# A change to a kernel

A Trainium2 kernel in Tile. Each change is traced through the code before it is run; then its result is given, and at the end why.

## The inputs

From the reference program:

~~~python
D_MODEL = 1024
BATCH = 1
SEQ = 1024
DEPTH = 1
GRID_W = 64
CTX_LEN = 256
N_DIR = 2
RET_HEADS = 4
RET_DK = 128
RET_DV = 128
RET_WIDTH = RET_HEADS * RET_DV
RET_CHUNK = 128
RWKV_HEADS = 8
RWKV_N = 64
RWKV_WIDTH = RWKV_HEADS * RWKV_N
DECAY_LORA = 32
AAA_LORA = 32
GATE_LORA = 96
D_FF = 2816
N_MOD = 9
ROPE_BASE = 10000.0
NORM_EPS = 1e-6
RET_GN_EPS = 1e-5
RWKV_GN_EPS = 64e-5
IN_SPLITS = (RET_WIDTH, 2 * RET_WIDTH, 3 * RET_WIDTH, 4 * RET_WIDTH,
             4 * RET_WIDTH + RWKV_WIDTH, 4 * RET_WIDTH + 2 * RWKV_WIDTH, 4 * RET_WIDTH + 3 * RWKV_WIDTH,
             4 * RET_WIDTH + 3 * RWKV_WIDTH + D_MODEL)
IN_WIDTH = 4 * RET_WIDTH + 3 * RWKV_WIDTH + 2 * D_MODEL
kernel_name = 'hybrid_retention_rwkv7_macaron_dit'
_first_inputs = setup_inputs
_narrow_inputs = setup_inputs
~~~

The reference program's inputs, by name, type and shape:

~~~text
x: float32 [1, 1024, 1024]
c: float32 [1, 1024]
ctx: float32 [1, 256, 1024]
c_ctx: float32 [1024]
w_mod: float32 [1, 1024, 9216]
b_mod: float32 [1, 9216]
g_ffn1: float32 [1, 1024]
ffn1_w_gate: float32 [1, 1024, 2816]
ffn1_w_up: float32 [1, 1024, 2816]
ffn1_w_down: float32 [1, 2816, 1024]
g_mix: float32 [1, 1024]
w_in: float32 [1, 1024, 5632]
ret_decay_logit: float32 [1, 2, 4]
w_ret_o: float32 [1, 512, 1024]
rwkv_mu_rkv: float32 [1, 3, 512]
rwkv_mu_x: float32 [1, 3, 1024]
rwkv_w0: float32 [1, 2, 512]
rwkv_w1: float32 [1, 2, 1024, 32]
rwkv_w2: float32 [1, 2, 32, 512]
rwkv_a0: float32 [1, 2, 512]
rwkv_a1: float32 [1, 2, 1024, 32]
rwkv_a2: float32 [1, 2, 32, 512]
rwkv_g1: float32 [1, 1024, 96]
rwkv_g2: float32 [1, 96, 512]
rwkv_k_k: float32 [1, 512]
rwkv_k_a: float32 [1, 512]
rwkv_r_k: float32 [1, 8, 64]
rwkv_ln_w: float32 [1, 512]
rwkv_ln_b: float32 [1, 512]
w_rwkv_o: float32 [1, 512, 1024]
w_out: float32 [1, 1024, 1024]
g_ffn2: float32 [1, 1024]
ffn2_w_gate: float32 [1, 1024, 2816]
ffn2_w_up: float32 [1, 1024, 2816]
ffn2_w_down: float32 [1, 2816, 1024]
g_final: float32 [1024]
~~~

## The kernel

This version passes the check below. Parts that the changes do not touch are left out, as marked.

~~~python
import math
from contextlib import ExitStack
import numpy as np
import concourse.bass as bass
import concourse.tile as tile
from concourse import mybir
from concourse.masks import make_identity
from concourse._compat import with_exitstack
F32 = mybir.dt.float32
F32R = mybir.dt.float32r
AF = mybir.ActivationFunctionType
ALU = mybir.AluOpType
PSUM = bass.MemoryType.PSUM
P = 128
D = 1024
KT = 8
TL = 1024
TC = 256
T = TL + TC
DFF = 2816
NF = DFF // P
EPS = 1e-6
GROUPS = ((0, 512, 0), (512, 512, 0), (1024, 256, 1))
class Kern:
    def __init__(self, tc, a):
        self.tc, self.nc, self.a = tc, tc.nc, a
    def rsqrt(self, pool, x, n, tag):
        nc, rows = self.nc, x.shape[0]
        s = pool.tile([rows, n], F32, tag=tag + "s", name=tag + "s")
        nc.scalar.activation(s, x, AF.Sqrt)
        y = pool.tile([rows, n], F32, tag=tag + "y", name=tag + "y")
        nc.vector.reciprocal(out=y, in_=s)
        t = pool.tile([rows, n], F32, tag=tag + "t", name=tag + "t")
        nc.vector.tensor_tensor(out=t, in0=y, in1=y, op=ALU.mult)
        nc.vector.tensor_tensor(out=t, in0=t, in1=x, op=ALU.mult)
        nc.vector.tensor_scalar(out=t, in0=t, scalar1=-0.5, scalar2=1.5, op0=ALU.mult, op1=ALU.add)
        nc.vector.tensor_tensor(out=y, in0=y, in1=t, op=ALU.mult)
        return y
    def wpools(self, ctx, nraw, nsplit, parts=1, **k):
        self.wraw = ctx.enter_context(self.tc.tile_pool(name="wraw", bufs=nraw, **k))
        self.wspl = ctx.enter_context(self.tc.tile_pool(name="wspl", bufs=nsplit, **k))
        self.parts = parts
    def unit(self, src, shape=1):
        nc = self.nc
        hi = self.wspl.tile([P, 1024], F32R, tag="whi", name="whi")
        lo = self.wspl.tile([P, 1024], F32R, tag="wlo", name="wlo")
        n, k = 1024 // self.parts, shape // self.parts
        for i in range(self.parts):
            raw = self.wraw.tile([P, n], F32, tag="wraw", name="wraw")
# ... lines 50 to 57 left out
    def cols(self, w, c0):
        return self.unit(w[:, c0:c0 + P].rearrange("(k p) c -> p k c", p=P), KT)
    def mm3(self, ps, w, ws, x, xs, start, stop, full=None):
        mm = self.nc.tensor.matmul
        xs = (full, xs) if full else xs
        mm(ps, w[0][:, ws], x[0][xs], start=start, stop=False)
        mm(ps, w[0][:, ws], x[1][xs], start=False, stop=False)
        mm(ps, w[1][:, ws], x[0][xs], start=False, stop=stop)
    def proj(self, ps, w, u, n):
        for k in range(KT):
            self.mm3(ps, w, slice(k * P, (k + 1) * P), u, (slice(None), k, slice(0, n)), k == 0, k == KT - 1)
    def bcast_rows(self, r, nb, pp, tag="nps"):
        rb = pp.tile([P, 512], F32, tag=tag, name="nrb")[:, :nb * P]
        for j in range(nb):
            self.nc.tensor.matmul(rb[:, j * P:(j + 1) * P], r[:, j:j + 1].to_broadcast([P, P]), self.ident, start=True, stop=True)
        return rb
    def inv_rms(self, ssq, nb, pool):
        ms = pool.tile([P, 4], F32, tag="nms", name="nms")[:, :nb]
        self.nc.vector.tensor_scalar(out=ms, in0=ssq, scalar1=1.0 / D, scalar2=EPS, op0=ALU.mult, op1=ALU.add)
        return self.rsqrt(pool, ms, nb, "nr%d" % nb)
    def sum_squares(self, h, c0, n, pool, pp, tag="nps"):
        nc = self.nc
        acc = pool.tile([P, 512], F32, tag="nacc", name="nacc")[:, :n]
        for k in range(KT):
            sq = acc if k == 0 else pool.tile([P, 512], F32, tag="nsq", name="nsq", bufs=2)[:, :n]
# ... lines 83 to 86 left out
        ps = pp.tile([P, 512], F32, tag=tag, name="nps")
# ... lines 88 to 90 left out
    def norm_rows(self, h, c0, n, pool, pp, tag="nps"):
        nb = n // P
        return self.bcast_rows(self.inv_rms(self.sum_squares(h, c0, n, pool, pp, tag), nb, pool), nb, pp, tag)
    def modulate(self, h, u, c0, n, rb, sc, sh, pool, nt=4):
        nc = self.nc
        for k in range(KT):
            t = pool.tile([P, 512], F32, tag="nt", name="nt", bufs=nt)[:, :n]
# ... lines 98 to 106 left out
    def columns(self, names, pool, pp, eng, tag):
        nc = self.nc
        rows = sum(n for _, n in names)
        t = pool.tile([P, P], F32, tag="vrow", name="vrow", bufs=1)
        r = 0
        for nm, n in names:
# ... lines 113 to 117 left out
        ps = pp.tile([P, 512], F32, tag="tp", name="vps")
        nc.tensor.transpose(ps[:, :rows], t[:rows, :], self.ident[:rows, :rows])
        v = self.keep.tile([P, rows], F32, tag=tag, name=tag)
        nc.vector.tensor_copy(out=v, in_=ps[:, :rows])
        r = 0
        for nm, n in names:
            self.vec[nm] = v[:, r:r + n]
            r += n
    def mod_first(self, pool, pm, pp, between):
        nc = self.nc
        ps = [pm.tile([P, 512], F32, tag="modr%d" % j, name="modr%d" % j) for j in range(4)]
        for k in range(KT):
            between(k)
            for i in range(2):
                w = pool.tile([P, 1024], F32, tag="modw", name="modw", bufs=16)
# ... lines 133 to 135 left out
        rows = [pool.tile([P, 1024], F32, tag="modw", name="modrow", bufs=16)[:2] for i in range(2)]
# ... lines 137 to 142 left out
        pt = pp.tile([P, 512], F32, tag="tp", name="modt")
# ... lines 144 to 146 left out
    def mod_out(self, ch, ps, nv):
        nc = self.nc
        out = []
        for v in range(nv):
            o = self.keep.tile([P, 8], F32, tag="mod%d_%d" % (ch, v), name="mod%d_%d" % (ch, v))
            nc.vector.tensor_tensor(out=o, in0=ps[:, v:v + 2 * 8:2], in1=self.vec["b_mod"][:, ch * 8:(ch + 1) * 8], op=ALU.add)
            out.append(o)
        return out
    def mod_dve(self, ch, nv, pool, pp, tag):
        nc = self.nc
        st = {}
        def piece(hf):
            if hf == 0:
                st["ps"] = pp.tile([P, 512], F32, tag=tag, name="modps")
            ps = st["ps"]
            acc = [pool.tile([P, 512], F32, tag="macc%d" % v, name="macc%d" % v, bufs=1) for v in range(nv)]
            c0 = ch * D + hf * 512
            for k in range(KT):
                w = pool.tile([P, 512], F32, tag="modw", name="modw")
# ... lines 166 to 179 left out
    def scale_of(self, g, m, name):
        o = self.keep.tile([P, 8], F32, tag=name, name=name)
        self.nc.vector.scalar_tensor_tensor(out=o, in0=m, scalar=1.0, in1=g, op0=ALU.add, op1=ALU.mult)
        return o
    def ffn(self, ctx, u, h, groups, wg, wu, wd, gates, G, extra=(), done=None, cut=512, two=False, **where):
        nc, tc = self.nc, self.tc
        hp = ctx.enter_context(tc.tile_pool(name="hid", bufs=G + 1, **where))
        tp = ctx.enter_context(tc.tile_pool(name="hidt", bufs=2, **where))
        pg = ctx.enter_context(tc.tile_pool(name="psgu", bufs=4, space=PSUM))
        pd = ctx.enter_context(tc.tile_pool(name="psd", bufs=3, space=PSUM))
        self.pg, self.pd = pg, pd
        extra = list(extra)
        def hidden(g_, u_, grp):
            c0, n, v = grp
            psg = pg.tile([P, 512], F32, tag="gu", name="psg")[:, :n]
            self.proj(psg, g_, u[c0], n)
            psu = pg.tile([P, 512], F32, tag="gu", name="psu")[:, :n]
            self.proj(psu, u_, u[c0], n)
            s = tp.tile([P, 512], F32, tag="sg", name="sg")[:, :n]
            nc.scalar.activation(s, psg, AF.Silu)
            nc.vector.tensor_tensor(out=s, in0=s, in1=psu, op=ALU.mult)
            hh = hp.tile([P, n], F32R, tag="hh%d" % c0, name="hh")
            nc.scalar.activation(hh, s, AF.Copy)
            hl = hp.tile([P, n], F32R, tag="hl%d" % c0, name="hl")
            nc.vector.tensor_tensor(out=hl, in0=s, in1=hh.bitcast(F32), op=ALU.subtract)
            return hh, hl
        def down(fs, grp, o=0, w=None):
            c0, n, v = grp
            w = w or n
            for m in range(KT):
                ps = pd.tile([P, 512], F32, tag="psd", name="psd")[:, :w]
                for i, (wd_, hid) in enumerate(fs):
                    self.mm3(ps, wd_, slice(m * P, (m + 1) * P), hid, slice(o, o + w), i == 0, i == len(fs) - 1, full=slice(None))
                hs = h[:, m, c0 + o:c0 + o + w]
                nc.vector.scalar_tensor_tensor(out=hs, in0=ps, scalar=gates()[v][:, m:m + 1], in1=hs, op0=ALU.mult, op1=ALU.add)
# ... lines 215 to 232 left out
        after = []
        def finish(grp, fs):
            c0, n, v = grp
            for o in range(0, n, cut):
                w = min(cut, n - o)
                down(fs, grp, o, w)
                if done:
                    after.append(lambda t=c0 + o, w=w: done(t, w))
# ... lines 241 to 255 left out
    def start(self, ctx, h, u):
        nc, tc, a = self.nc, self.tc, self.a
        sp = ctx.enter_context(tc.tile_pool(name="s0", bufs=2, side="right"))
        sm = ctx.enter_context(tc.tile_pool(name="s0w", bufs=1))
        pp = ctx.enter_context(tc.tile_pool(name="s0p", bufs=2, space=PSUM, side="right"))
        pm = ctx.enter_context(tc.tile_pool(name="s0m", bufs=1, space=PSUM))
        self.columns([("c", 8), ("c_ctx", 8)], sp, pp, nc.sync, "vecc")
        self.cs = self.keep.tile([P, KT, 2], F32, tag="cs", name="cs")
        nc.scalar.activation(self.cs[:, :, 0], self.vec["c"], AF.Silu)
        nc.scalar.activation(self.cs[:, :, 1], self.vec["c_ctx"], AF.Silu)
        ssq = {c0: sp.tile([P, 4], F32, tag="ssq%d" % c0, name="ssq", bufs=1)[:, :n // P] for c0, n, v in GROUPS}
        def tokens(c0, j):
            tb = c0 // P + j
            xt = sp.tile([P, D], F32, tag="xt", name="xt")
# ... lines 270 to 273 left out
            for half in range(2):
                ps = pp.tile([P, 512], F32, tag="tp", name="xps")
# ... lines 276 to 283 left out
        def rows(c0, n):
            return self.bcast_rows(self.inv_rms(ssq[c0], n // P, sp), n // P, pp)
        def between(k):
            if k % 2 == 0:
                tokens(0, k // 2)
            if k == 1:
                self.columns([("b_mod", 72), ("g_ffn1", 8), ("g_mix", 8), ("g_ffn2", 8), ("g_final", 8)], sp, pp, nc.scalar, "vec0")
# ... lines 291 to 299 left out
    def ffn1(self, ctx, h, u, done):
# ... lines 301 to 303 left out
        def pools(name, bufs):
            now[:] = [sx.enter_context(tc.tile_pool(name=name, bufs=bufs, side="right")), sx.enter_context(tc.tile_pool(name=name + "p", bufs=1, space=PSUM, side="right"))]
        def swap():
            sx.close()
            pools("n2", 1)
        pools("modp", 3)
        def gate1():
            for p in self.mod_dve(2, 2, *now, "mps"):
                p()
            for v in range(2):
                g = self.keep.tile([P, 8], F32, tag="g1_%d" % v, name="g1_%d" % v)
                nc.vector.tensor_scalar(out=g, in0=self.mods[2][v], scalar1=0.5, scalar2=None, op0=ALU.mult)
                gates.append(g)
        side = [gate1]
# ... lines 318 to 321 left out
LAT = ((0, 512), (512, 512))
ALL = ((0, 512), (512, 512), (1024, 256))
TURN = (ALL[0], ALL[2], ALL[1])
PADW = 1284
def pcol(c0):
    return c0 + 1 if c0 < TL else c0 + 3
class Mixer:
    def __init__(self, K, cst):
        self.K, self.nc, self.tc, self.a, self.cst = K, K.nc, K.tc, K.a, cst
        self.dram = {}
    def scratch(self, ctx):
        pool = ctx.enter_context(self.tc.tile_pool(name="dram", bufs=1, space=bass.MemoryType.DRAM))
        for nm, shape in (("h", [P, KT, TL]), ("r", [4, P, TL]), ("k", [4, P, T]), ("v", [4, P, T]), ("kk", [4, P, T]), ("wah", [P, T]), ("wal", [P, T]), ("na0", [4, P, T]), ("na1", [4, P, T]), ("td0", [4, P, T]), ("td1", [4, P, T]),
                          ("g", [4, P, TL]), ("q", [4, P, TL]), ("rk", [4, P, T]), ("rv", [4, P, T]), ("sg", [4, P, TL]),
                          ("gret", [KT, P, TL]), ("grw", [KT, P, TL])):
            self.dram[nm] = pool.tile(shape, F32, tag=nm, name="d_" + nm)
        for i in range(2):
            self.dram["u", i] = pool.tile([P, KT, T], F32, tag="u%d" % i, name="d_u%d" % i)
        for p in range(8):
            for nm, shape in (("bv", [4, P, P]), ("y", [P, 512]), ("rw", [4, P, P])):
                self.dram[nm, p] = pool.tile(shape, F32, tag=nm + str(p), name="d_" + nm + str(p))
    def split(self, hi, lo, src, eng=None):
        nc = self.nc
        nc.scalar.activation(hi, src, AF.Copy)
        (eng or nc.vector).tensor_tensor(out=lo, in0=src, in1=hi.bitcast(F32), op=ALU.subtract)
    def zero_pads(self, pad):
        nc = self.nc
        nc.gpsimd.memset(pad[:, 0:1], 0.0)
        nc.gpsimd.memset(pad[:, TL + 1:TL + 3], 0.0)
        nc.gpsimd.memset(pad[:, PADW - 1:PADW], 0.0)
    def lora(self, u, pool, pp, pk):
# ... lines 353 to 355 left out
        for part in range(2):
            ncol = P if part == 0 else 96
            groups = ALL if part == 0 else LAT
            raw = pool.tile([P, KT, P], F32, tag="lraw", name="lraw", bufs=1)[:, :, :ncol]
# ... lines 360 to 367 left out
            wb = pool.tile([P, KT, P], F32, tag="lwb", name="lwb", bufs=1)[:, :, :ncol]
# ... lines 369 to 372 left out
            wa = pool.tile([P, KT, P], F32, tag="lwa", name="lwa", bufs=1)[:, :, :ncol]
            nc.vector.scalar_tensor_tensor(out=wa, in0=wb, scalar=-2.0, in1=raw, op0=ALU.mult, op1=ALU.add)
            sp = []
            for w, nm in ((wa, "a"), (wb, "b")):
                hi = K.wspl.tile([P, KT, P], F32R, tag="whi", name="lhi")[:, :, :ncol]
                lo = K.wspl.tile([P, KT, P], F32R, tag="wlo", name="llo")[:, :, :ncol]
                self.split(hi, lo, w, nc.gpsimd)
                sp.append((hi, lo))
            def pr(ps, w, c0, n):
                for k in range(KT):
                    us = (slice(None), k, slice(0, n))
                    nc.tensor.matmul(ps, w[0][:, k], u[c0][0][us], start=k == 0, stop=False)
                    nc.tensor.matmul(ps, w[0][:, k], u[c0][1][us], start=False, stop=False)
                    nc.tensor.matmul(ps, w[1][:, k], u[c0][0][us], start=False, stop=k == KT - 1)
            if part == 0:
                w2 = self.lora_weights(pool)
            pad = pool.tile([P, PADW], F32, tag="pad", name="lpad")[:ncol]
            self.zero_pads(pad)
            for c0, n in groups:
                ps = pp.tile([P, 512], F32, tag="mm", name="lps")[:ncol, :n]
                pr(ps, sp[1], c0, n)
                nc.scalar.activation(pad[:, pcol(c0):pcol(c0) + n], ps, AF.Copy)
            if part:
                g2 = pool.tile([P, 512], F32, tag="lt", name="g2")[:96]
                nc.sync.dma_start(out=g2, in_=a["rwkv_g2"][0])
                g2h, g2l = (pool.tile([P, 512], F32R, tag="g2" + s, name="g2" + s, bufs=1)[:96] for s in "hl")
                self.split(g2h, g2l, g2)
            for c0, n in groups:
                ps = pp.tile([P, 512], F32, tag="mm", name="lps")[:ncol, :n]
                pr(ps, sp[0], c0, n)
                t = pool.tile([P, 512], F32, tag="lt", name="lt")[:ncol, :n]
# ... lines 404 to 406 left out
                if part == 0:
                    nc.scalar.activation(t[:64], t[:64], AF.Tanh)
                    th, tl = (pool.tile([P, 512], F32R, tag="lw" + s, name="lw" + s, bufs=1)[:, :n] for s in "hl")
# ... lines 410 to 415 left out
                th, tl = (pool.tile([P, 512], F32R, tag="lg" + s, name="lg" + s)[:96] for s in "hl")
                self.split(th, tl, t)
                def out(c0=c0, n=n, th=th, tl=tl):
                    for hp in range(4):
                        ps = pk.tile([P, 512], F32, tag="kk", name="gps")
                        hs = slice(hp * P, (hp + 1) * P)
                        for j, (x, y) in enumerate(((g2h, th), (g2h, tl), (g2l, th))):
                            nc.tensor.matmul(ps, x[:, hs], y, start=j == 0, stop=j == 2)
                        o = pool.tile([P, 512], F32, tag="lo", name="lo")
                        nc.scalar.activation(o, ps, AF.Copy)
                        nc.sync.dma_start(out=self.dram["g"][hp, :, c0:c0 + n], in_=o)
                late.append(out)
        return late
    def lora_weights(self, pool):
        nc, v = self.nc, self.K.vec
        w2 = pool.tile([96, 4, 512], F32R, tag="l2w", name="l2w", bufs=1)
        for q in range(4):
            src = self.a["rwkv_w2" if q < 2 else "rwkv_a2"][0, q % 2]
            raw = pool.tile([P, 512], F32, tag="lt", name="l2r")[:96]
# ... lines 435 to 438 left out
        self.hw0 = pool.tile([P, 16], F32, tag="hw0", name="hw0", bufs=1)
        for j, nm in enumerate(("rwkv_w0", "rwkv_a0")):
# ... lines 441 to 443 left out
    def lora_out(self, c0, n, w2, pool, pk):
        nc = self.nc
        st = {}
        def piece(q):
            if q == 0:
                st["x"] = pool.tile([96, 4, 512], F32R, tag="l2x", name="l2x", bufs=1)[:, :, :n]
# ... lines 450 to 453 left out
            for h0 in (0, 2):
                self.turns = self.turns[1:] + self.turns[:1]
                o = pool.tile([P, KT, P], F32, tag=self.turns[0], name="l2o", bufs=1).rearrange("p k c -> p (k c)").rearrange("p (h t) -> p h t", h=2)[:, :, :n]
                for j in range(2):
                    hp = h0 + j
                    ps = pk.tile([P, 512], F32, tag="l2", name="l2ps", bufs=2)[:, :n]
# ... lines 460 to 465 left out
    def rkv(self, u, pool, pp, pk):
        nc, K, a = self.nc, self.K, self.a
        mu = K.vec["rwkv_mu_rkv"]
        om = K.keep.tile([P, 12], F32, tag="om", name="om")
        nc.vector.tensor_scalar(out=om, in0=mu, scalar1=-1.0, scalar2=1.0, op0=ALU.mult, op1=ALU.add)
        hm = K.keep.tile([P, 12], F32, tag="hm", name="hm")
        nc.vector.tensor_scalar(out=hm, in0=mu, scalar1=0.5, scalar2=None, op0=ALU.mult)
        late = []
        def heads(j, nm, hps):
            groups = LAT if j == 0 else ALL
            ws = [K.cols(a["w_in"][0], 2048 + 512 * j + hp * P) for hp in hps]
            pads = [pool.tile([P, PADW], F32, tag="pad", name="rpad") for hp in hps]
            for pad in pads:
                self.zero_pads(pad)
            for c0, n in groups:
                for w, pad in zip(ws, pads):
                    ps = pp.tile([P, 512], F32, tag="mm", name="rps")[:, :n]
# ... lines 483 to 487 left out
            for hp, pad in zip(hps, pads):
                s = pool.tile([P, T], F32, tag="rs", name="rs", bufs=3)
# ... lines 490 to 502 left out
        for j, nm in ((2, "v"), (0, "r")):
# ... lines 504 to 507 left out
    def unit_keys(self, hp, k, pool, pp):
        nc, K = self.nc, self.K
        kc = K.vec["rwkv_k_k"][:, hp:hp + 1]
        for c0, n in ALL:
            ks = k[:, c0:c0 + n]
            sq, x, y = (pool.tile([P, 512], F32, tag="kk%d" % i, name="kk%d" % i, bufs=1)[:, :n] for i in range(3))
            nc.scalar.activation(sq, ks, AF.Square, scale=kc)
            ps = pp.tile([P, 512], F32, tag="kk", name="kkps")[:, :n]
# ... lines 516 to 525 left out
    def groups(self, which, u, here=False):
        for c0, n in which:
            for k in range(KT):
                for i in range(2):
                    if not here:
                        self.nc.sync.dma_start(out=u[i][:, k, :n].bitcast(F32), in_=self.dram["u", i][:, k, c0:c0 + n])
            yield c0, n, u
            here = False
    def block(self, u, n, col, pp):
        ps = pp.tile([P, 512], F32, tag="f", name="fps")[:, :n]
        self.K.proj(ps, self.K.cols(self.a["w_in"][0], col), u, n)
        return ps
    def qkvg(self, u, pool, pp):
        nc, a = self.nc, self.a
        for c0, n, u in self.groups(TURN, u, True):
            lat = c0 < TL
            if lat:
                cs = {}
                for k in ("cos", "sin"):
                    cs[k] = pool.tile([P, 512], F32, tag=k, name=k, bufs=1)
                    nc.sync.dma_start(out=cs[k], in_=a["cst_" + k][:, c0:c0 + n])
            for hd in range(4):
                for i, nm in enumerate(("q", "rk", "rv", "sg")):
# ... lines 549 to 551 left out
                    t = pool.tile([P, 512], F32, tag="gs", name="gs")[:, :n]
# ... lines 553 to 557 left out
                    if i < 2 and lat:
                        sw = pool.tile([P, 512], F32, tag="rsw", name="rsw", bufs=1)
# ... lines 560 to 566 left out
    def gates(self, u, pool, pp):
        for c0, n, u in self.groups(LAT[::-1], u, True):
            for m0, nm in ((3584, "gret"), (4608, "grw")):
                for m in range(8):
                    ps = self.block(u, n, m0 + m * P, pp)
                    g = pool.tile([P, 512], F32, tag="gs", name="gs")
                    self.nc.scalar.activation(g, ps, AF.Tanh, scale=0.5)
                    self.nc.sync.dma_start(out=self.dram[nm][m, :, c0:c0 + n], in_=g)
def host_consts():
# ... lines 576 to 593 left out
    for z in range(2):
        ta, tr = (t if z == 0 else 63 - t), t
        ja, jr = (j if z == 0 else 63 - j), j
        for e in range(2):
            A, R = slice(ab(e), ab(e) + 64), slice(64 - ab(e), 128 - ab(e))
# ... lines 599 to 602 left out
C = 64
def ab(c):
    return 0 if c % 2 else 64
CE = math.exp(-0.5)
PAIRS = ([8, 9] + list(range(8)), [9, 8] + list(range(7, -1, -1)))
class Rwkv(Mixer):
    def consts_b(self, keep):
        nc, K, a, cst = self.nc, self.K, self.a, self.cst
        v = K.vec
        self.ka2 = keep.tile([P, 8], F32, tag="ka2", name="ka2")
        nc.vector.tensor_scalar(out=self.ka2[:, 0:4], in0=v["rwkv_k_a"], scalar1=-1.0, scalar2=None, op0=ALU.mult)
        nc.vector.tensor_scalar(out=self.ka2[:, 4:8], in0=v["rwkv_k_a"], scalar1=-1.0, scalar2=1.0, op0=ALU.mult, op1=ALU.add)
        self.cc = keep.tile([P, 2], F32, tag="cc", name="cc")
        nc.vector.memset(self.cc[:, 0:1], -0.5 * CE)
        nc.vector.memset(self.cc[:, 1:2], 0.5 * CE)
        self.one = keep.tile([P, 8, 65], F32, tag="one", name="one")
        nc.vector.memset(self.one, 0.0)
        nc.vector.memset(self.one[:, :, 0:1], 1.0)
        self.S = [keep.tile([P, 4, P], F32, tag="S%d" % z, name="S%d" % z) for z in range(2)]
        for z in range(2):
            nc.vector.memset(self.S[z], 0.0)
    def prep(self, s, z, ring, tmp, pp):
        nc, K = self.nc, self.K
        TT = nc.vector.tensor_tensor
# ... lines 627 to 630 left out
        for nm in ("r", "k", "v", "kk")[0 if lat else 1:]:
            d[nm] = tmp.tile([P, 4, P], F32, tag="in_" + nm, name="in_" + nm)
            nc.sync.dma_start(out=d[nm], in_=self.dram[nm][:, :, t0:t0 + P].rearrange("h p t -> p h t"))
        w = tmp.tile([P, 8, 65], F32, tag="w", name="w", bufs=2)
        wi = tmp.tile([P, 8, 65], F32, tag="wi", name="wi", bufs=2)
        ta = tmp.tile([P, 4, P], F32, tag="ta", name="ta", bufs=2)
        m = tmp.tile([P, 4, P], F32, tag="m", name="m", bufs=2)
        for x, nm in ((m, "td"), (ta, "na")):
# ... lines 639 to 650 left out
        ar = ring.tile([P, 4, 4, C], F32, tag="ar", name="ar")
        bk = tmp.tile([P, 4, 4, C], F32, tag="bk", name="bk")
        pc = ring.tile([P, 8], F32, tag="pc", name="pc")
# ... lines 654 to 665 left out
        ar = ar.rearrange("p h f t -> p h (f t)").rearrange("p h (c x) -> p h c x", x=P)
        bk = bk.rearrange("p h f t -> p h (f t)").rearrange("p h (c x) -> p h c x", x=P)
        g = ring.tile([P, 2, 4, 2, P], F32, tag="g", name="g")
        for h0 in range(0, 4, 2):
            pss = [pp.tile([P, 2, 2, P], F32, tag="mm", name="gps") for h in range(2)]
# ... lines 671 to 676 left out
            for h in range(2):
                if lat:
                    TT(out=g[:, :, h0:h0 + 2, h].rearrange("p e j x -> p j e x"), in0=pss[h], in1=self.cst["msk"][:, z].unsqueeze(1).to_broadcast([P, 2, 2, P]), op=ALU.mult)
                else:
                    for e in range(2):
                        xs = slice(ab(e), ab(e) + C)
                        TT(out=g[:, e, h0:h0 + 2, h, xs], in0=pss[h][:, :, e, xs], in1=self.cst["msk"][:, z, e:e + 1, xs].to_broadcast([P, 2, C]), op=ALU.mult)
        if z == 0 and lat:
            x = d["r"]
            for hp in range(4):
                nc.vector.scalar_tensor_tensor(out=x[:, hp], in0=m[:, hp], scalar=K.vec["rwkv_r_k"][:, hp:hp + 1], in1=x[:, hp], op0=ALU.mult, op1=ALU.mult)
            ps = pp.tile([P, 4, P], F32, tag="mm", name="bops")
            for hp in range(4):
                nc.tensor.matmul(ps[:, hp], self.cst["blk"], x[:, hp], start=True, stop=True)
            TT(out=x, in0=d["v"], in1=ps, op=ALU.mult)
            nc.sync.dma_start(out=self.dram["bv", p].rearrange("h p t -> p h t"), in_=x)
        nc.gpsimd.tensor_tensor(out=bk.rearrange("p h c x -> p (h c) x"), in0=bk.rearrange("p h c x -> p (h c) x"), in1=pc.unsqueeze(2).to_broadcast([P, 8, P]), op=ALU.mult)
        bt = ring.tile([P, 4, 2, P], F32, tag="bt", name="bt")
        for h0 in range(0, 4, 2):
            ps = pp.tile([P, 2, 2, P], F32, tag="mm", name="btps")
# ... lines 697 to 700 left out
        wv = ring.tile([P, 4, 2, P], F32, tag="wv", name="wv")
        ps = pp.tile([P, 4, P], F32, tag="mm", name="vtps")
        for hp in range(4):
            nc.tensor.transpose(ps[:, hp], d["v"][:, hp], K.ident)
        for e in range(2):
            r = slice(64 * e, 64 * e + 64)
            nc.scalar.activation(wv[r, :, e], ps[r], AF.Copy)
        return {"p": p, "ar": ar, "g": g, "bt": bt, "wv": wv, "pc": pc}
    def inverse(self, g, eng, tmp):
        nc = self.nc
        d0, d1 = (self.scr.tile([2, 2, 8, 32, 32], F32, tag="scr%d" % i, name="scr%d" % i) for i in range(2))
        n = tmp.tile([P, 32, 32], F32, tag="invn", name="invn", bufs=2)
        x = tmp.tile([P, 8, 32], F32, tag="invx", name="invx", bufs=2)
        t = tmp.tile([P, 72], F32, tag="invt", name="invt", bufs=2)
# ... lines 715 to 732 left out
    def join(self, g, tmp, pq):
        nc, K = self.nc, self.K
        tt = tmp.tile([P, 8, 32], F32, tag="tt", name="tt")
        for e in range(2):
            of, os = ab(e), ab(e) + 32
            rf, rs = slice(of, of + 32), slice(os, os + 32)
            gb = lambda r, q, c: g[r, e, q // 2, q % 2, c]
            pst, psh, psx = (pq.tile([P, 8, 32], F32, tag="us", name=nm) for nm in ("tps", "hps", "xps"))
            for q in range(8):
                nc.tensor.matmul(pst[rf, q], gb(rf, q, rf), K.ident[rf, rf], start=True, stop=True, tile_position=(of, of))
            nc.scalar.activation(tt[rf], pst[rf], AF.Copy)
            for q in range(8):
                nc.tensor.matmul(psh[rs, q], gb(rf, q, rs), tt[rf, q], start=True, stop=True, tile_position=(of, os))
            nc.scalar.activation(tt[rs], psh[rs], AF.Copy)
            for q in range(8):
                nc.tensor.matmul(psx[rf, q], tt[rs, q], gb(rs, q, rs), start=True, stop=True, tile_position=(os, of))
            nc.vector.tensor_copy(out=g[rf, e, :, :, rs].rearrange("p a b t -> p (a b) t"), in_=psx[rf])
    def chain(self, un, z, y, first, last, tmp, ps_):
        nc = self.nc
        p, ar, g, bt, wv, pc = (un[k] for k in ("p", "ar", "g", "bt", "wv", "pc"))
        mm = nc.tensor.matmul
        hc = [slice(64 * h, 64 * h + 64) for h in range(2)]
        every = [(hp, h) for hp in range(4) for h in range(2)]
        lat, S = p < 8, self.S[z]
        f4 = lambda x: x.rearrange("p h v -> p (h v)")
        for e in (0, 1) if z == 0 else (1, 0):
            A, R = slice(ab(e), ab(e) + 64), slice(64 - ab(e), 128 - ab(e))
            q = ps_.tile([P, 4, P], F32, tag="q", name="q")
            qr, ac = (slice(0, P), slice(0, P)) if lat else (A, A)
            for hp in range(4):
                mm(q[qr, hp], ar[:, hp, e, ac], S[:, hp], start=hp == 0, stop=False)
            for hp, h in every:
                mm(q[A, hp, hc[h]], g[R, e, hp, h, A], wv[R, hp, e, hc[h]], start=False, stop=(hp, h) == (3, 1))
            qa = tmp.tile([P, 4, P], F32, tag="qa", name="qa")
            nc.scalar.activation(qa[A], q[A], AF.Copy)
            us = ps_.tile([P, 4, P], F32, tag="us", name="u")
            for hp, h in every:
                mm(us[A, hp, hc[h]], g[A, e, hp, h, A], qa[A, hp, hc[h]], start=True, stop=True)
            nc.scalar.activation(wv[A, :, e], us[A], AF.Copy)
            if not (last and e == 1 - z):
                st = us.rearrange("p h v -> p (h v)")[:, :256].rearrange("p (h v) -> p h v", h=4)
                for hp, h in every:
                    mm(st[hc[h], hp], bt[:, hp, e, hc[h]], wv[:, hp, e, hc[h]], start=True, stop=True)
                for h in range(2):
                    nc.gpsimd.tensor_tensor(out=S[hc[h], :, hc[h]], in0=S[hc[h], :, hc[h]], in1=pc[hc[h], e::2].unsqueeze(2).to_broadcast([64, 4, 64]), op=ALU.mult)
                for h in range(2):
                    nc.vector.tensor_tensor(out=S[hc[h], :, hc[h]], in0=S[hc[h], :, hc[h]], in1=st[hc[h]], op=ALU.add)
            if lat:
                for hp, h in every:
                    mm(q[R, hp, hc[h]], g[:, e, hp, h, R], wv[:, hp, e, hc[h]], start=False, stop=(hp, h) == (3, 1))
                if first:
                    nc.scalar.activation(y[R], f4(q[R]), AF.Copy)
                else:
                    nc.vector.tensor_tensor(out=y[R], in0=y[R], in1=f4(q[R]), op=ALU.add)
            yield
    def readout(self, p, y, tmp, pp):
        nc, K = self.nc, self.K
        t0 = p * P
        b3 = [P, 8, 64]
        y3 = y.rearrange("p (h v) -> p h v", v=64)
        mu = tmp.tile([P, 8], F32, tag="ymu", name="ymu")
        nc.vector.tensor_reduce(out=mu, in_=y3, axis=mybir.AxisListType.X, op=ALU.add)
        nc.vector.tensor_scalar(out=mu, in0=mu, scalar1=1.0 / 64, scalar2=None, op0=ALU.mult)
        nc.vector.tensor_tensor(out=y3, in0=y3, in1=mu.unsqueeze(2).to_broadcast(b3), op=ALU.subtract)
        sq = tmp.tile(b3, F32, tag="ysq", name="ysq", bufs=2)
        nc.scalar.activation(sq, y3, AF.Square)
        var = tmp.tile([P, 8], F32, tag="yvar", name="yvar")
        nc.vector.tensor_reduce(out=var, in_=sq, axis=mybir.AxisListType.X, op=ALU.add)
        nc.vector.tensor_scalar(out=var, in0=var, scalar1=1.0 / 64, scalar2=64e-5, op0=ALU.mult, op1=ALU.add)
        rs = K.rsqrt(tmp, var, 8, "yr")
        nc.vector.tensor_tensor(out=y3, in0=y3, in1=rs.unsqueeze(2).to_broadcast(b3), op=ALU.mult)
        ps = pp.tile([P, 4, P], F32, tag="us", name="ytps")
        for hp in range(4):
            nc.tensor.transpose(ps[:, hp], y[:, hp * P:(hp + 1) * P], K.ident)
        o = sq.rearrange("p a b -> p (a b)").rearrange("p (a b) -> p a b", a=4)
        for hp in range(4):
            nc.vector.tensor_scalar(out=o[:, hp], in0=ps[:, hp], scalar1=K.vec["rwkv_ln_w"][:, hp:hp + 1], scalar2=K.vec["rwkv_ln_b"][:, hp:hp + 1], op0=ALU.mult, op1=ALU.add)
        x = y.rearrange("p (h t) -> p h t", h=4)
        for src, op in ((self.dram["bv", p], ALU.add), (self.dram["g"][:, :, t0:t0 + P], ALU.mult)):
            nc.sync.dma_start(out=x, in_=src.rearrange("h p t -> p h t"))
            nc.gpsimd.tensor_tensor(out=o, in0=o, in1=x, op=op)
        nc.sync.dma_start(out=self.dram["rw", p].rearrange("h p t -> p h t"), in_=o)
    def recurrences(self, ctx):
        nc, tc = self.nc, self.tc
        pool = lambda nm, bufs, **k: ctx.enter_context(tc.tile_pool(name=nm, bufs=bufs, **k))
        tmp, ring, ct = pool("btmp", 1), pool("bring", 4), pool("bct", 2)
        self.scr = pool("bscr", 2, space=bass.MemoryType.DRAM)
        pp, pc = pool("bpp", 2, space=PSUM, side="right"), pool("bpc", 2, space=PSUM)
        items = [(s, z) for s in range(10) for z in range(2)]
        un, seen = {}, set()
        def ready(i):
            s, z = items[i]
            un[i] = self.prep(s, z, ring, tmp, pp)
            self.inverse(un[i]["g"], nc.vector, tmp)
        for i in range(3):
            ready(i)
        late, joined = [], set()
        def join(i):
            if i in un and i not in joined:
                joined.add(i)
                self.join(un[i]["g"], tmp, pc)
        for s in range(10):
            old, ys, late, runs = late, [], [], []
            for z in range(2):
                u = un[2 * s + z]
                p, y = u["p"], None
                if p < 8:
                    y = ct.tile([P, 512], F32, tag="y", name="y", bufs=3)
                    if p in seen:
                        nc.sync.dma_start(out=y, in_=self.dram["y", p])
                    ys.append((p, y))
                runs.append(self.chain(u, z, y, p not in seen, s == 9, ct, pc))
                join(2 * s + z)
                next(runs[z])
            for p, y in old:
                self.readout(p, y, ct, pc)
            for z, x in enumerate(runs):
                next(x)
                if z == 0:
                    join(2 * s + 2)
            for p, y in ys:
                if p in seen:
                    late.append((p, y))
                else:
                    nc.sync.dma_start(out=self.dram["y", p], in_=y)
                    seen.add(p)
            for i in (2 * s + 3, 2 * s + 4):
                if i < 20:
                    ready(i)
            join(2 * s + 3)
        for p, y in late:
            self.readout(p, y, ct, pc)
    def fill(self, u, pf):
        rpool = lambda ctx, nm, bufs: ctx.enter_context(self.tc.tile_pool(name=nm, bufs=bufs, side="right"))
        for f in (self.qkvg, self.gates):
            with ExitStack() as s1:
                self.K.wpools(s1, 2, 2, 2, side="right")
                f(u, rpool(s1, f.__name__, 2), pf)
    def retentions(self, ctx, ro, pp):
        rt = ctx.enter_context(self.tc.tile_pool(name="rtmp", bufs=1, side="right"))
        self.gammas(rt)
        cst = {}
        for k in ("dqe", "dif", "tri"):
            cst[k] = rt.tile(list(self.a["cst_" + k].shape), F32, tag="c_" + k, name="c_" + k)
            self.nc.scalar.dma_start(out=cst[k], in_=self.a["cst_" + k])
        steps = [self.retention(hd, ro, cst, rt, pp) for hd in range(4)]
        for i in (0, 0, 1, 0, 1, 0, 2, 1, 2, 1, 3, 2, 3, 2, 3, 3):
            next(steps[i], None)
    def gammas(self, keep):
        nc, a = self.nc, self.a
        x = keep.tile([P, 8], F32, tag="gx", name="gx")
        nc.scalar.dma_start(out=x, in_=a["ret_decay_logit"][0].rearrange("z h -> (z h)").unsqueeze(0).to_broadcast([P, 8]))
        t = [keep.tile([P, 8], F32, tag="gt%d" % i, name="gt%d" % i) for i in range(5)]
        nc.vector.scalar_tensor_tensor(out=t[0], in0=x, scalar=-1.0, in1=x, op0=ALU.mult, op1=ALU.min)
        nc.scalar.activation(t[0], t[0], AF.Exp)
        nc.vector.tensor_scalar(out=t[1], in0=t[0], scalar1=1.0, scalar2=None, op0=ALU.add)
        nc.scalar.activation(t[2], t[1], AF.Ln)
        nc.vector.tensor_scalar(out=t[1], in0=t[1], scalar1=-1.0, scalar2=None, op0=ALU.add)
        nc.vector.tensor_scalar(out=t[3], in0=t[1], scalar1=0.0, scalar2=None, op0=ALU.is_equal)
        nc.vector.tensor_tensor(out=t[2], in0=t[2], in1=t[3], op=ALU.add)
        nc.vector.tensor_tensor(out=t[1], in0=t[1], in1=t[3], op=ALU.add)
        nc.vector.reciprocal(out=t[4], in_=t[1])
        nc.vector.tensor_tensor(out=t[2], in0=t[2], in1=t[4], op=ALU.mult)
        nc.vector.tensor_tensor(out=t[2], in0=t[2], in1=t[0], op=ALU.mult)
        lg = keep.tile([P, 8], F32, tag="lg", name="lg")
        nc.vector.scalar_tensor_tensor(out=lg, in0=x, scalar=0.0, in1=t[2], op0=ALU.min, op1=ALU.subtract)
        self.dchunk = keep.tile([P, 8], F32, tag="dchunk", name="dchunk")
        nc.scalar.activation(self.dchunk, lg, AF.Exp, scale=128.0)
        ks = 128 ** -0.5
        idx = keep.tile(list(a["cst_idx"].shape), F32, tag="c_idx", name="c_idx")
        nc.scalar.dma_start(out=idx, in_=a["cst_idx"])
        self.dk = keep.tile([P, 8], F32, tag="dk", name="dk")
        for z in range(2):
            nc.scalar.activation(self.dk[:, 4 * z:4 * z + 4], lg[:, 4 * z:4 * z + 4], AF.Exp, scale=idx[:, z:z + 1])
        nc.vector.tensor_scalar(out=self.dk, in0=self.dk, scalar1=ks, scalar2=None, op0=ALU.mult)
        self.lg = lg
    def masks(self, hd, keep, cst):
        nc, lg = self.nc, self.lg
        dq = []
        for z in range(2):
            d = keep.tile([P, P], F32, tag="dq%d" % z, name="dq%d" % z)
            nc.scalar.activation(d, cst["dqe"][:, z], AF.Exp, scale=lg[:, 4 * z + hd:4 * z + hd + 1])
            dq.append(d)
        ms = [keep.tile([P, P], F32, tag="gm%d" % z, name="gm%d" % z) for z in range(2)]
        for z in range(2):
            nc.scalar.activation(ms[z], cst["dif"][:, z], AF.Exp, scale=lg[:, 4 * z + hd:4 * z + hd + 1])
            nc.vector.scalar_tensor_tensor(out=ms[z], in0=ms[z], scalar=128 ** -0.5, in1=cst["tri"][:, z], op0=ALU.mult, op1=ALU.mult)
        nc.vector.tensor_tensor(out=ms[0], in0=ms[0], in1=ms[1], op=ALU.add)
        return dq, ms[0]
    def retention(self, hd, ro, cst, pool, pp):
        nc, K = self.nc, self.K
        four = lambda nm: pp.tile([P, 4, P], F32, tag="f", name=nm)
        q = pool.tile([P, TL], F32, tag="rq", name="rq")
        k = pool.tile([P, T], F32, tag="rk", name="rk")
        vt = pool.tile([P, 10, P], F32, tag="rkt", name="rvt", bufs=2)
        nc.sync.dma_start(out=vt, in_=self.dram["rv"][hd].rearrange("p (b t) -> p b t", t=P))
        for x, nm in ((k, "rk"), (q, "q")):
            nc.sync.dma_start(out=x, in_=self.dram[nm][hd])
        blocks = [(b0, min(4, 10 - b0)) for b0 in range(0, 10, 4)]
        vh = pool.tile([P, 10, P], F32, tag="rv", name="rv", bufs=2)
        for b0, nb in blocks:
            ps = four("vps")
            for j in range(nb):
                nc.tensor.transpose(ps[:, j], vt[:, b0 + j], K.ident)
            nc.scalar.activation(vh[:, b0:b0 + nb], ps[:, :nb], AF.Copy)
        kt = [pool.tile([P, 10, P], F32, tag="rkt", name="rkt", bufs=2) for z in range(2)]
        for b0, nb in blocks:
# ... lines 940 to 942 left out
            for z in range(2):
                nc.scalar.activation(kt[z][:, b0:b0 + nb], ps[:, :nb], AF.Copy, scale=self.dk[:, 4 * z + hd:4 * z + hd + 1])
        yield
        st = [pool.tile([P, 8, P], F32, tag="rst%d" % z, name="rst%d" % z) for z in range(2)]
        for z, seq in enumerate(([8, 9] + list(range(7)), [9, 8] + list(range(7, 0, -1)))):
            cur = None
            for s0 in range(0, 9, 4):
                ps = four("stps")
                for j, c in enumerate(seq[s0:s0 + 4]):
                    nc.tensor.matmul(ps[:, j], kt[z][:, c], vh[:, c], start=True, stop=True)
                for j in range(min(4, 9 - s0)):
                    s = s0 + j
                    if s == 0:
                        dst = pool.tile([P, P], F32, tag="rs0", name="rs0")
                        nc.vector.tensor_copy(out=dst, in_=ps[:, j])
                    else:
                        dst = st[z][:, (s - 1) if z == 0 else (8 - s)]
                        nc.vector.scalar_tensor_tensor(out=dst, in0=cur, scalar=self.dchunk[:, 4 * z + hd:4 * z + hd + 1], in1=ps[:, j], op0=ALU.mult, op1=ALU.add)
                    cur = dst
        dq, gm = self.masks(hd, pool, cst)
        q4 = lambda c0: q[:, c0 * P:(c0 + 4) * P].rearrange("p (c t) -> p c t", t=P)
        pm = {}
        for c0 in (0, 4):
# ... lines 966 to 968 left out
            pm[c0] = pool.tile([P, 4, P], F32, tag="rpm", name="rpm", bufs=2)
            nc.vector.tensor_tensor(out=pm[c0], in0=ps, in1=gm.unsqueeze(1).to_broadcast([P, 4, P]), op=ALU.mult)
        yield
        yt = pool.tile([P, 8, P], F32, tag="ryt", name="ryt")
        mv = pool.tile([P, 8, 2], F32, tag="rmv", name="rmv")
        for c0 in (0, 4):
            qd = [pool.tile([P, 4, P], F32, tag="rqd%d" % z, name="rqd", bufs=1) for z in range(2)]
# ... lines 976 to 978 left out
            for j in range(4):
                for z in range(2):
                    nc.tensor.matmul(py[:, j], qd[z][:, j], st[z][:, c0 + j], start=z == 0, stop=False)
                nc.tensor.matmul(py[:, j], pm[c0][:, j], vh[:, c0 + j], start=False, stop=True)
            nc.scalar.activation(yt[:, c0:c0 + 4], py, AF.Copy)
            for c in range(c0, c0 + 4):
                bs = pool.tile([P, 6], F32, tag="rbs", name="rbs", bufs=2)
# ... lines 986 to 988 left out
        sg = pool.tile([P, TL], F32, tag="rsg", name="rsg")
        nc.sync.dma_start(out=sg, in_=self.dram["sg"][hd])
        ve = pool.tile([P, 8], F32, tag="rve", name="rve")
        nc.vector.tensor_scalar(out=ve, in0=mv[:, :, 1], scalar1=1e-5, scalar2=None, op0=ALU.add)
        rs = K.rsqrt(pool, ve, 8, "rr")
        nc.vector.tensor_scalar(out=rs, in0=rs, scalar1=0.5, scalar2=None, op0=ALU.mult)
        for c0 in (0, 4):
# ... lines 996 to 1001 left out
            nc.vector.tensor_tensor(out=sg[:, cs], in0=sg[:, cs], in1=ps.rearrange("p c t -> p (c t)"), op=ALU.mult)
            self.split(ro[0][:, hd, cs], ro[1][:, hd, cs], sg[:, cs])
class Rest(Rwkv):
    def heads(self, big, nm):
        return big.tile([P, 4, TL], F32R, tag="h", name=nm + "h"), big.tile([P, 4, TL], F32R, tag="l", name=nm + "l")
    def heads_in(self, x, pool):
        for c0, n in LAT:
            for k in range(4):
                t = pool.tile([P, 512], F32, tag="t0", name="t0")
                for j in range(4):
                    self.nc.sync.dma_start(out=t[:, j * P:(j + 1) * P], in_=self.dram["rw", c0 // P + j][k])
                self.split(x[0][:, k, c0:c0 + n], x[1][:, k, c0:c0 + n], t)
    def heads_out(self, x, wo, gate, pool, pp, out):
        nc, K = self.nc, self.K
        for m in range(KT):
            if m % 2 == 0:
                w = K.unit(self.a[wo][0][:, m * P:(m + 2) * P].rearrange("(k p) c -> p k c", p=P), 4)
            for c0, n in LAT:
                gt = pool.tile([P, 512], F32, tag="gt", name=gate)
                nc.sync.dma_start(out=gt, in_=self.dram[gate][m, :, c0:c0 + n])
                ps = pp.tile([P, 512], F32, tag="mm", name="rwps")
                for k in range(4):
# ... lines 1024 to 1026 left out
    def merge_rwkv(self, h, big, pool, pp):
        def out(m, c0, n, gt, ps):
            self.nc.vector.scalar_tensor_tensor(out=h[:, m, c0:c0 + n], in0=gt, scalar=1.0, in1=ps, op0=ALU.add, op1=ALU.mult)
        x = self.heads(big, "rw")
        self.heads_in(x, pool)
        self.heads_out(x, "w_rwkv_o", "grw", pool, pp, out)
    def merge_ret(self, x, h, u, pool, pp):
        nc = self.nc
        def out(m, c0, n, gt, ps):
            nc.vector.scalar_tensor_tensor(out=gt, in0=gt, scalar=1.0, in1=ps, op0=ALU.add, op1=ALU.mult)
            nc.vector.tensor_tensor(out=gt, in0=gt, in1=h[:, m, c0:c0 + n], op=ALU.add)
            hi, lo = (x[:, m] for x in u[c0])
            nc.scalar.activation(hi, gt, AF.Copy, scale=0.5)
            nc.vector.scalar_tensor_tensor(out=lo, in0=gt, scalar=0.5, in1=hi.bitcast(F32), op0=ALU.mult, op1=ALU.subtract)
        self.heads_out(x, "w_ret_o", "gret", pool, pp, out)
    def residual(self, u, h, pp, done):
        nc, K = self.nc, self.K
        for ms in ((0, 1), (2, 3, 4), (5, 6, 7)):
            ws = [(m, K.cols(self.a["w_out"][0], m * P)) for m in ms]
            for c0, n in LAT:
                for m, w in ws:
                    hs = h[:, m, c0:c0 + n]
                    nc.sync.dma_start(out=hs, in_=self.dram["h"][:, m, c0:c0 + n])
                    ps = pp.tile([P, 512], F32, tag="mm", name="ops")
                    K.proj(ps, w, u[c0], n)
# ... lines 1052 to 1054 left out
    def final(self, h, out, c0, n, pool, pn, pp, gf):
# ... lines 1056 to 1058 left out
        for b in range(nb):
            o = pool.tile([P, 2, 512], F32, tag="o", name="o", bufs=2)
            t0 = c0 + b * P
            for half in range(2):
                ps = pp.tile([P, 512], F32, tag="gu", name="fps")
# ... lines 1064 to 1068 left out
def tile_kernel(ctx, tc, a, out):
    nc = tc.nc
    K = Kern(tc, a)
    K.mods, K.vec = {}, {}
    M = Rest(K, {})
    M.scratch(ctx)
    K.keep = ctx.enter_context(tc.tile_pool(name="keep", bufs=1))
    K.ident = K.keep.tile([P, P], F32, tag="ident", name="ident")
    make_identity(nc, K.ident)
    K.ones = K.keep.tile([P, 2], F32, tag="ones", name="ones")
    nc.vector.memset(K.ones, 1.0)
    def consts(names, pool):
        for k in names:
            t = pool.tile(list(a["cst_" + k].shape), F32, tag="c_" + k, name="c_" + k)
            nc.scalar.dma_start(out=t, in_=a["cst_" + k])
            M.cst[k] = t
    right = lambda ctx, nm: ctx.enter_context(tc.tile_pool(name=nm, bufs=1, side="right"))
    left = lambda ctx, nm, bufs=1: ctx.enter_context(tc.tile_pool(name=nm, bufs=bufs))
    banks = lambda ctx, nm, bufs, **k: ctx.enter_context(tc.tile_pool(name=nm, bufs=bufs, space=PSUM, **k))
    hl = lambda pool, c0, n, t="": (pool.tile([P, KT, n], F32R, tag="uh" + t, name="uh"), pool.tile([P, KT, n], F32R, tag="ul" + t, name="ul"))
# ... lines 1089 to 1094 left out
    h = right(s2, "h").tile([P, KT, T], F32, tag="h", name="h")
# ... lines 1096 to 1105 left out
        def rest(sc=K.sc2):
            K.modulate(h, u[c0], c0, n, rb, sc, K.mods[3][v], pool, 4)
            for i in range(2):
                nc.sync.dma_start(out=M.dram["u", i][:, :, c0:c0 + n], in_=u[c0][i].bitcast(F32))
# ... lines 1110 to 1116 left out
        pp, pk = banks(s, "app", 4), banks(s, "apk", 2)
# ... lines 1118 to 1131 left out
    ro = M.heads(left(s2, "cro"), "ro")
    with ExitStack() as s:
        M.retentions(s, ro, banks(s, "rp", 4, side="right"))
    pp = banks(s1, "cpp", 4)
    pool = right(rs, "u")
    u = {c0: hl(pool, c0, n, str(c0)) for c0, n in LAT}
    h = right(rs, "h").tile([P, KT, TL], F32, tag="h", name="h")
    K.wpools(sw, 2, 3, side="right")
# ... lines 1140 to 1149 left out
    g2 = K.keep.tile([P, 8], F32, tag="g2", name="g2")
# ... lines 1151 to 1156 left out
    with ExitStack() as s:
        fp, pn = left(s, "ftmp"), banks(s, "fpp", 1)
        gf = fp.tile([P, D], F32, tag="gf", name="gf")
# ... lines 1160 to 1164 left out
_INS = ["x", "c", "ctx", "c_ctx", "w_mod", "b_mod", "g_ffn1", "ffn1_w_gate", "ffn1_w_up", "ffn1_w_down", "g_mix", "w_in",
# ... lines 1166 to 1168 left out
def kernel(**inputs):
# ... lines 1170 to 1181 left out
    for n, v in arrays.items():
        args[n[3:-5]] = nc.dram_tensor(n, v.shape, _mybir.dt.from_np(v.dtype), kind="ExternalInput").ap()
    out = nc.dram_tensor("out_0_dram", (1, TL, D), F32, kind="ExternalOutput").ap()
# ... lines 1185 to 1189 left out
~~~

## The check

Each version is built for the chip and then run in the instruction-level simulator with its race detector on. The run must end, and the outputs must be finite and agree with the reference within bounds. A version can fail by a data race, a semaphore race, a deadlock, NaN or inf, wrong values, a read of memory that it has not written, or a refusal by the build. The simulator fills memory that was never written with NaN and refuses most reads of bytes that still belong to an earlier tile. Tile gives a tile its slot at its first write; tiles of one tag take their slots in the order in which the code first writes them, while other ready work may be reordered; a deadlock over slots is found when the kernel is built.

## Change 1, to the kernel above

~~~diff
--- before.py
+++ after.py
@@ -809,9 +809,9 @@
             nc.vector.tensor_scalar(out=o[:, hp], in0=ps[:, hp], scalar1=K.vec["rwkv_ln_w"][:, hp:hp + 1], scalar2=K.vec["rwkv_ln_b"][:, hp:hp + 1], op0=ALU.mult, op1=ALU.add)
         x = y.rearrange("p (h t) -> p h t", h=4)
         for src, op in ((self.dram["bv", p], ALU.add), (self.dram["g"][:, :, t0:t0 + P], ALU.mult)):
-            nc.sync.dma_start(out=x, in_=src.rearrange("h p t -> p h t"))
+            nc.scalar.dma_start(out=x, in_=src.rearrange("h p t -> p h t"))
             nc.gpsimd.tensor_tensor(out=o, in0=o, in1=x, op=op)
-        nc.sync.dma_start(out=self.dram["rw", p].rearrange("h p t -> p h t"), in_=o)
+        nc.scalar.dma_start(out=self.dram["rw", p].rearrange("h p t -> p h t"), in_=o)
     def recurrences(self, ctx):
         nc, tc = self.nc, self.tc
         pool = lambda nm, bufs, **k: ctx.enter_context(tc.tile_pool(name=nm, bufs=bufs, **k))
@@ -837,9 +837,9 @@
                 u = un[2 * s + z]
                 p, y = u["p"], None
                 if p < 8:
-                    y = ct.tile([P, 512], F32, tag="y", name="y", bufs=3)
+                    y = ct.tile([P, 512], F32, tag="y", name="y", bufs=2)
                     if p in seen:
-                        nc.sync.dma_start(out=y, in_=self.dram["y", p])
+                        nc.scalar.dma_start(out=y, in_=self.dram["y", p])
                     ys.append((p, y))
                 runs.append(self.chain(u, z, y, p not in seen, s == 9, ct, pc))
                 join(2 * s + z)
@@ -854,7 +854,7 @@
                 if p in seen:
                     late.append((p, y))
                 else:
-                    nc.sync.dma_start(out=self.dram["y", p], in_=y)
+                    nc.scalar.dma_start(out=self.dram["y", p], in_=y)
                     seen.add(p)
             for i in (2 * s + 3, 2 * s + 4):
                 if i < 20:
@@ -869,13 +869,13 @@
                 self.K.wpools(s1, 2, 2, 2, side="right")
                 f(u, rpool(s1, f.__name__, 2), pf)
     def retentions(self, ctx, ro, pp):
-        rt = ctx.enter_context(self.tc.tile_pool(name="rtmp", bufs=1, side="right"))
+        rt, rl = (ctx.enter_context(self.tc.tile_pool(name=nm, bufs=1, side="right")) for nm in ("rtmp", "rload"))
         self.gammas(rt)
         cst = {}
         for k in ("dqe", "dif", "tri"):
             cst[k] = rt.tile(list(self.a["cst_" + k].shape), F32, tag="c_" + k, name="c_" + k)
             self.nc.scalar.dma_start(out=cst[k], in_=self.a["cst_" + k])
-        steps = [self.retention(hd, ro, cst, rt, pp) for hd in range(4)]
+        steps = [self.retention(hd, ro, cst, rt, rl, pp) for hd in range(4)]
         for i in (0, 0, 1, 0, 1, 0, 2, 1, 2, 1, 3, 2, 3, 2, 3, 3):
             next(steps[i], None)
     def gammas(self, keep):
@@ -919,23 +919,23 @@
             nc.vector.scalar_tensor_tensor(out=ms[z], in0=ms[z], scalar=128 ** -0.5, in1=cst["tri"][:, z], op0=ALU.mult, op1=ALU.mult)
         nc.vector.tensor_tensor(out=ms[0], in0=ms[0], in1=ms[1], op=ALU.add)
         return dq, ms[0]
-    def retention(self, hd, ro, cst, pool, pp):
+    def retention(self, hd, ro, cst, pool, load, pp):
         nc, K = self.nc, self.K
         four = lambda nm: pp.tile([P, 4, P], F32, tag="f", name=nm)
         q = pool.tile([P, TL], F32, tag="rq", name="rq")
-        k = pool.tile([P, T], F32, tag="rk", name="rk")
-        vt = pool.tile([P, 10, P], F32, tag="rkt", name="rvt", bufs=2)
+        vt = load.tile([P, 10, P], F32, tag="rkt", name="rvt", bufs=2)
+        k = load.tile([P, T], F32, tag="rk", name="rk")
         nc.sync.dma_start(out=vt, in_=self.dram["rv"][hd].rearrange("p (b t) -> p b t", t=P))
         for x, nm in ((k, "rk"), (q, "q")):
             nc.sync.dma_start(out=x, in_=self.dram[nm][hd])
         blocks = [(b0, min(4, 10 - b0)) for b0 in range(0, 10, 4)]
-        vh = pool.tile([P, 10, P], F32, tag="rv", name="rv", bufs=2)
+        vh = load.tile([P, 10, P], F32, tag="rv", name="rv", bufs=2)
         for b0, nb in blocks:
             ps = four("vps")
             for j in range(nb):
                 nc.tensor.transpose(ps[:, j], vt[:, b0 + j], K.ident)
             nc.scalar.activation(vh[:, b0:b0 + nb], ps[:, :nb], AF.Copy)
-        kt = [pool.tile([P, 10, P], F32, tag="rkt", name="rkt", bufs=2) for z in range(2)]
+        kt = [load.tile([P, 10, P], F32, tag="rkt", name="rkt", bufs=2) for z in range(2)]
         for b0, nb in blocks:
             ps = four("ktps")
             for j in range(nb):
~~~

### Trace

1. The diff in order.
- `readout`: the two loads into `x` (a view of `y`) and the store to `dram["rw", p]` move from the sync to the scalar queue.
- `recurrences`, `y` tile: tag `y` of pool `bct` goes from 3 slots to 2; the reload of `dram["y", p]` moves to scalar.
- `recurrences`, store of `y` to `dram["y", p]`: moves to scalar.
- `retentions`: a second right-side pool `rload` is opened beside `rtmp` and passed on.
- `retention`: the signature gains `load`; tags `rk`, `rkt` (bufs 2) and `rv` (bufs 2) move to `rload`; the `vt` and `k` tile calls swap.

2. The scalar-queue moves. Are the operands legal? Each transfer is fp32 to fp32, between SBUF and DRAM, without cast or accumulate. The Trainium skill's DMA page makes SP and ACT alike the HWDGE issuers for plain copies. Each `[P, 4, P]` side has partitions in dim 0: `src.rearrange("h p t -> p h t")` has p outermost, and `x` steps 128 elements inside its partition row. With 128 outermost on both sides the descriptors are 512 runs, far below the per-engine limit. Legal.

3. Could the move lose an order? The same page warns that one queue does not order a read after an earlier write; a completion semaphore is needed. The pair at risk is `nc.scalar.dma_start(out=self.dram["y", p], in_=y)` and the later `nc.scalar.dma_start(out=y, in_=self.dram["y", p])`. For p=4 the store is at the end of s=5 and the reload at the start of s=6, the tightest pair. `dram["y", p]` is a tile of the DRAM pool in `scratch`, so Tile records the write and the read and puts a wait on the DMA completion between them. `dram["rw", p]` is such a tile too, read in `heads_in` on sync. In `readout` the second load into `x` follows the gpsimd add that reads `x`: a tracked write after read. Ordered by dependencies, not by queue.

4. Who holds slots of tag `y`? With `PAIRS`, s=0 and s=1 give p of 8 or 9, no tile. For s>=2, z=0 has p=s-2 and z=1 has p=9-s.
- s=2: p=0, 7, both first. Written by `nc.scalar.activation(y[R], ...)`, stored at the end of s. Two slots.
- s=3, 4, 5: pairs 1,6; 2,5; 3,4. Each takes a slot once an earlier store has read it; those stores come earlier in the code. The two R ranges of a chain are 0..63 and 64..127, so the store reads only written rows.
- s=6: p=4, 3, both in `seen`. Loaded, then added to; they go to `late` instead of a store.
- s=7: `old` holds y4 and y3, and p=5 is loaded before the readouts are written in the code. Both slots are occupied.

5. Is the s=7 load a cycle? Load y5 needs y4 or y3 released, hence `readout(4, y4)` or `readout(3, y3)`, which stand later in the code. Other ready work may be reordered, so the question is whether a readout depends on y5 through some other tag.
- Its data: y4 was finished by the second `next(x)` of s=6. `bv[4]` was written by an earlier `prep`, and `g` before the recurrences.
- Tags `ymu`, `ysq`, `yvar` and the rsqrt tags are in `ct` with 2 slots, used only by readouts; at s=7 no user is open.
- `ytps` uses PSUM tag `us` of `bpc`, 2 banks. In tag order it follows the `u` tiles of both first chain steps. This is the candidate.

6. Do those `us` tiles need y5? In chain z=0, `us` is read by `nc.scalar.activation(wv[A, :, e], us[A], AF.Copy)`, and its view `st` by the vector add into S. Neither touches `y`. What hangs on y5 is `y[R] + q[R]`, which holds one `q` bank. Chain z=1's first step takes the other `q` bank: tag `q` has 2, and the `q` tiles of s=6 were released by the adds into y4 and y3, which need nothing from s=7. Hence z=1 makes its `qa` (2 slots, freed by the `us` matmuls) and its `u`, then frees `us`. Any `join` tiles between use `us`, `tt` and `g` only.

7. Continuing. `ytps` of readout 4 gets a bank; its last reader of y4 is the gpsimd multiply by `g`. Then y5 takes that slot, with a wait on that read. Readout 3 goes likewise and y2 (z=1 at s=7) takes its slot. Both `q` adds complete, and the second chain steps obtain `q` banks; they come after the readouts in the code and are not needed by them. s=8 (p=6, 1) and s=9 (p=7, 0) repeat this. After the loop the last two readouts need no new `y`. The cost is overlap, not a cycle.

8. Could the ACT queue itself block, with load y5 standing in front of readout 4's ACT work? The `Square` and `Sqrt` of the readout sit on ACT. A load without a slot is not placed until a release is scheduled, since the slot comes at the first write; ACT instructions of the readout are then placed ahead of it. The vector add into y5 is likewise held back behind the readout's vector work. No inverted queue order follows.

9. Ring tiles: `ready(17)` and `ready(18)` follow the second steps of s=7, with 4 slots, and are no input of readouts 4 and 3. Closed.

10. `rtmp` and `rload`: the generator is unpacked in order, so `rtmp` opens first and `rload` second on the same `ctx`, closing in reverse. Sizes per partition: `rk` 5120, `rkt` 10240, `rv` 10240 bytes leave one pool and enter the other, so the sum is unchanged (all multiples of 128). `recurrences` likewise opens `btmp`, `bring` and `bct` before their tiles.

11. Retention tags by hand. `rkt` order per head is still vt, kt0, kt1: vt is freed by its transposes, so kt1 takes its slot. Order of steps 0,0,1,0,1,0,2: head 1's vt and kts come after head 0's state matmuls in step two. `rv` with 2 slots: vh0 and vh1 live together, vh2 follows head 0's third step. The `vt`/`k` call swap changes no first write; the DMA lines keep their order. `rq` stays in `rtmp`: its head 1 load may wait for head 0's third part, but head 1's `vps` and key transposes need only `vt` and `k`, so the `f` banks flow. Names `k`, `vt`, `vh`, `kt` are bound as before for the left-out lines 940 to 942, 966 to 968, 976 to 978; whether 996 to 1001 use a moved tag is unseen.

12. Weighing: `y` 3 to 2 also saves 2048 bytes, so space falls. The riskiest access is the s=7 load of y5 into a slot still owed to a readout. It is closed by the wv copy and S add, which free `us` without `y`, and by the second `q` bank. No fault is found in the printed lines; the forecast is a pass, with the remaining doubt on slot scheduling.

Verdict before the run: it passes the check (chance of passing: 88 in 100).

### Result

The version passed the check.

## Why change 1 passed

A near version deadlocked:

~~~text
DeadlockException: Deadlock detected!
Tile y_15228 (needed by I-15229, InstDMACopy from kernel.py::842) is waiting for a slot of tag 'y' (without tag= or offset=, a tile's tag is its name) of pool 'bct' (bufs=2); all of that tag's slots are held by y_14573, y_14621.
Tile in_kk_16270 (needed by I-16271, InstDMACopy from kernel.py::633) is waiting for a slot of tag 'in_kk' (without tag= or offset=, a tile's tag is its name) of pool 'btmp' (bufs=1); all of that tag's slots are held by in_kk_15716.
[cut]
~~~

From that version to this one:

~~~diff
--- before.py
+++ after.py
@@ -810,7 +810,7 @@
         x = y.rearrange("p (h t) -> p h t", h=4)
         for src, op in ((self.dram["bv", p], ALU.add), (self.dram["g"][:, :, t0:t0 + P], ALU.mult)):
-            nc.sync.dma_start(out=x, in_=src.rearrange("h p t -> p h t"))
+            nc.scalar.dma_start(out=x, in_=src.rearrange("h p t -> p h t"))
             nc.gpsimd.tensor_tensor(out=o, in0=o, in1=x, op=op)
-        nc.sync.dma_start(out=self.dram["rw", p].rearrange("h p t -> p h t"), in_=o)
+        nc.scalar.dma_start(out=self.dram["rw", p].rearrange("h p t -> p h t"), in_=o)
     def recurrences(self, ctx):
         nc, tc = self.nc, self.tc
@@ -840,20 +840,20 @@
                     y = ct.tile([P, 512], F32, tag="y", name="y", bufs=2)
                     if p in seen:
-                        nc.sync.dma_start(out=y, in_=self.dram["y", p])
+                        nc.scalar.dma_start(out=y, in_=self.dram["y", p])
                     ys.append((p, y))
                 runs.append(self.chain(u, z, y, p not in seen, s == 9, ct, pc))
                 join(2 * s + z)
                 next(runs[z])
+            for p, y in old:
+                self.readout(p, y, ct, pc)
             for z, x in enumerate(runs):
                 next(x)
                 if z == 0:
                     join(2 * s + 2)
-            for p, y in old:
-                self.readout(p, y, ct, pc)
             for p, y in ys:
                 if p in seen:
                     late.append((p, y))
                 else:
-                    nc.sync.dma_start(out=self.dram["y", p], in_=y)
+                    nc.scalar.dma_start(out=self.dram["y", p], in_=y)
                     seen.add(p)
             for i in (2 * s + 3, 2 * s + 4):
~~~

The easiest place to break is `y = ct.tile([P, 512], F32, tag="y", name="y", bufs=2)`. At s=7 both slots still hold y4 and y3, put in `late` at s=6 and now in `old`, so the load of y5 waits for `readout`. That is safe because `for p, y in old:` stands between the first `next(runs[z])` and the second `next(x)`. `ytps` then asks for a `us` bank after only the first steps' tiles, and those are freed by the `wv` copy and the add into `S`, neither of which uses `y`.

In the near version the readouts stood after both second steps. The two `q` banks wait for `y[R]` plus `q[R]`, hence for y5 and y2; the second steps need a `q` bank before their `qa` and `us` tiles; `ytps` follows those in tag order; and y5 waits for the readout. The message shows a `y` DMA waiting while `y_14573` and `y_14621` hold both slots, likely y4 and y3 at s=7. The `us` and `q` links come from the code, since the message is cut. The `in_kk` wait is likely downstream. The rule, from the check's text and the message, is that tiles of one tag are first written in code order and a tile waits for a slot. The queue moves keep tracked dependencies.

On a chip. No chip run of this version is shown, and a pass in the simulator leaves that open.

The trace in hindsight. The forecast was right. Steps 5 to 7 decided it: step 5 named `ytps` and tag `us` as the candidate for a cycle, step 6 freed `us` without y5 and gave z=1 the other `q` bank, and step 7 carried the slots on. The near version's deadlock fits that path once the readouts stand after the second steps; the diff also moves four DMA lines from sync to scalar, and that change of queue does not enter the cycle. Recounted: the s=7 pair is p=5 and p=2, `ready(17)` and `ready(18)`, 2048 bytes saved. Step 8's account of placement was a belief about the builder; the pass settles that this order builds. Step 11's `rq` wait and step 5's claim that `g` was written before rest partly on left-out lines.

To carry over. When a tag loses a slot, follow the waiting tile through the tags its release needs, here `us` and `q`, and check that the releasing code stands before any first write that itself waits on the new tile.
